# A change to a kernel

A Trainium2 kernel in raw Bass. Each change is traced through the code before it is run; then its result is given, and at the end why.

## The inputs

From the reference program:

~~~python
D_MODEL = 1024
BATCH = 1
SEQ = 128
DEPTH = 1
DEC_BATCH = 1
DEC_SEQ = 512
PAST_LEN = 128
GRID_W = 64
CHUNK = 128
GMLP_WIDTH = 1024
GMLP_GROUPS = 8
GMLP_GROUP_DIM = GMLP_WIDTH // GMLP_GROUPS
SSD_INNER = 2 * D_MODEL
SSD_HEADDIM = 64
SSD_HEADS = SSD_INNER // SSD_HEADDIM
SSD_GROUPS = 4
SSD_HPG = SSD_HEADS // SSD_GROUPS
SSD_STATE = 128
SSD_CONV = 5
SSD_CONV_CH = SSD_INNER + 2 * SSD_GROUPS * SSD_STATE
N_EXPERTS = 16
N_EXPERT_GROUPS = 4
EXPERTS_PER_GROUP = N_EXPERTS // N_EXPERT_GROUPS
TOP_K = 2
D_EXPERT = 512
N_MOD = 6
EPS = 1e-6
IN_PROJ_DIM = 2 * D_MODEL + 2 * GMLP_WIDTH + SSD_INNER + SSD_CONV_CH + 2 * SSD_HEADS
IN_SPLITS = (
    D_MODEL,
    2 * D_MODEL,
    2 * D_MODEL + GMLP_WIDTH,
    2 * D_MODEL + 2 * GMLP_WIDTH,
    2 * D_MODEL + 2 * GMLP_WIDTH + SSD_INNER,
    2 * D_MODEL + 2 * GMLP_WIDTH + SSD_INNER + SSD_CONV_CH,
    2 * D_MODEL + 2 * GMLP_WIDTH + SSD_INNER + SSD_CONV_CH + SSD_HEADS,
)
~~~

The reference program's inputs, by name, type and shape:

~~~text
x_prompt: float32 [1, 128, 1024]
x_sample: float32 [1, 512, 1024]
state_ssd: float32 [1, 1, 2, 32, 64, 128]
c: float32 [1, 1024]
c_ctx: float32 [1024]
w_mod: float32 [1, 1024, 6144]
b_mod: float32 [1, 6144]
norm1_w: float32 [1, 1024]
w_in: float32 [1, 1024, 9280]
gmlp_norm_w: float32 [1, 1024]
gmlp_ws: float32 [1, 8, 128, 128]
gmlp_bs: float32 [1, 8, 128]
conv_w: float32 [1, 5, 3072]
conv_b: float32 [1, 3072]
dt_bias: float32 [1, 2, 32]
a_log: float32 [1, 2, 32]
d_skip: float32 [1, 32]
ssd_norm_w: float32 [1, 2048]
w_branch_a: float32 [1, 1024, 1024]
w_branch_b: float32 [1, 2048, 1024]
w_out: float32 [1, 1024, 1024]
norm2_w: float32 [1, 1024]
router_w: float32 [1024, 16]
router_bias: float32 [16]
w_gate_e: float32 [1, 16, 1024, 512]
w_up_e: float32 [1, 16, 1024, 512]
w_down_e: float32 [1, 16, 512, 1024]
final_norm_w: float32 [1024]
~~~

## The kernel

This version passes the check below. Parts that the changes do not touch are left out, as marked.

~~~python
import concourse.bass as bass
from concourse import mybir
from contextlib import ExitStack
F32 = mybir.dt.float32
F32R = mybir.dt.float32r
BF16 = mybir.dt.bfloat16
I32 = mybir.dt.int32
U32 = mybir.dt.uint32
ALU = mybir.AluOpType
ACT = mybir.ActivationFunctionType
AX = mybir.AxisListType
P = 128
# ... lines 13 to 18 left out
G = 4
# ... lines 20 to 51 left out
        self.ps = ctx.enter_context(nc.psum_tensor("banks", [P, 8, 512], F32))
# ... lines 53 to 744 left out
def stage_ssd(kit, io, scr, out):
# ... lines 746 to 772 left out
    names = ("states_loaded", "sums_done", "exps_done", "scales_done", "sums_turned", "sums_taken", "sums_stored", "gaps_done", "decays_done", "rows_timed",
             "cb_done", "cb_masked", "matrix_ready", "off_done", "off_scaled", "y_done", "skip_ready", "y_steps", "rest_ready", "state_product",
             "state_carried", "context_state")
    (states_loaded, sums_done, exps_done, scales_done, sums_turned, sums_taken, sums_stored, gaps_done, decays_done, rows_timed,
     cb_done, cb_masked, matrix_ready, off_done, off_scaled, y_done, skip_ready, y_steps, rest_ready, state_product,
# ... lines 778 to 786 left out
    subs = [(c, g, q) for c in chunks for g in range(G) for q in range(2)]
    NS, N0 = len(subs), 8
# ... lines 789 to 795 left out
    x_at = {j: [] for j in range(NS)}
    for x in range(NX, NF):
        x_at[(x - NX) * 2 // 3].append(x)
    for x, (d, c, g) in enumerate(bwd):
        x_at[subs.index((c, g, 0))].append(NF + x)
# ... lines 801 to 814 left out
    for i in range(NP - EARLY):
        at_sub[i * NS // (NP - EARLY)] = EARLY + i
    with nc.Block() as block:
        @block.sync
        def _(sp):
# ... lines 820 to 825 left out
            def spread(j):
                c, g, q = subs[j]
# ... lines 828 to 842 left out
            for x, (d, c, g) in enumerate(ctx_states):
# ... lines 844 to 846 left out
            def store_piece(i):
                if i < 0:
                    return
                if i + 2 < NP:
                    load_piece(i + 2)
                sp.wait_ge(mod_taken, i + 1)
                if i + 2 < NP:
                    load_bias(i + 2)
                sp.dma_start(scr["mod"][:, P * i:P * (i + 1)], MR[0:2, i % 2, :]).then_inc(mod_stored[i % 2], 16)
            for i in range(EARLY):
                store_piece(i - 1)
            for j in range(NS):
                if j + SLOTS < NS:
                    spread(j + SLOTS)
                if j in at_sub:
                    store_piece(at_sub[j] - 1)
            store_piece(NP - 1)
            for j in range(2):
                sp.wait_ge(state_stored[j], 16 * NX // 2)
                sp.wait_ge(mod_stored[j], 16 * NP // 2)
        @block.gpsimd
        def _(pool):
            def time_rows(j):
                c, g, q = subs[j]
                if j >= 3:
                    pool.wait_ge(y_done, j - 2)
                hs = heads4(g, q).start
                rows = byhead(X[:, c, g * GW + q * 256:g * GW + (q + 1) * 256], 4)
                dt = DT[:, c, :].rearrange("p (d h) -> p d h", d=2)[:, :, hs:hs + 4]
                nc.gpsimd.tensor_tensor(XT[:, 2 * (j % 3):2 * (j % 3) + 2, :].rearrange("p d (h n) -> p d h n", h=4),
                                        rows.unsqueeze(1).broadcast_to([P, 2, 4, HD]),
                                        dt.unsqueeze(3).broadcast_to([P, 2, 4, HD]), ALU.mult).then_inc(rows_timed, 1)
            def finish_y(j):
                c, g, q = subs[j]
                pool.wait_ge(off_scaled, j - N0 + 1)
                pool.wait_ge(skip_ready, j + 1)
                nc.gpsimd.tensor_tensor(OF[:, j % 2, 1, :], YK[:, j % 2, :], OF[:, j % 2, 1, :], ALU.add).then_inc(rest_ready, 1)
                pool.wait_ge(y_steps, j + 1)
                pool.wait_ge(rest_ready, j - N0 + 1)
                nc.gpsimd.tensor_tensor(X[:, c, g * GW + q * 256:g * GW + (q + 1) * 256], V1[:, j % 2, :], OF[:, j % 2, 1, :],
                                        ALU.add).then_inc(y_whole, 1)
            pool.wait_ge(scales_done, 2)
            for x in range(0, NX, 2):
                weigh(pool, nc.gpsimd, x)
            time_rows(0)
            time_rows(1)
            pool.wait_ge(states_loaded, 48)
            for j, (c, g, q) in enumerate(subs):
                if 2 <= j < N0 + 2:
                    pool.wait_ge(y_steps, j - 1)
                nc.gpsimd.tensor_tensor(byhead(YK[:, j % 2, :], 4), byhead(X[:, c, g * GW + q * 256:g * GW + (q + 1) * 256], 4),
                                        DSK[:, heads4(g, q)].unsqueeze(2).broadcast_to([P, 4, HD]),
                                        ALU.mult).then_inc(skip_ready, 1)
                if j + 2 < NS:
                    time_rows(j + 2)
                for x in x_at[j]:
                    weigh(pool, nc.gpsimd, x)
                if j > N0:
                    finish_y(j - 1)
            finish_y(NS - 1)
        @block.tensor
        def _(pe):
            def state(x):
                d, c, g = states[x]
                pe.wait_ge(rows_weighed[x % 2], x // 2 + 1)
                if x >= NF:
                    pe.wait_ge(state_carried, x - NX)
                elif x >= NX + 2:
                    pe.wait_ge(state_carried, x - NX - 1)
                elif x >= 2:
                    pe.wait_ge(context_state, x - 1)
                b, bt = bank_of(x), Bt[:, c, g * P:(g + 1) * P]
                if x < NX:
                    for q in range(4):
                        last = nc.tensor.matmul(ps[:, b, q * P:(q + 1) * P], XD[:, x % 2, q * P:(q + 1) * P], bt,
                                                start=True, stop=True)
                else:
                    last = nc.tensor.matmul(ps[:, b, :], bt, XD[:, x % 2, :], start=True, stop=True)
                last.then_inc(state_product, 1)
            def prepare(j):
# ... lines 927 to 934 stand in the diff
                pe.wait_ge(mod_weights[i % 2], 16 * (i // 2 + 1))
                if i:
                    pe.wait_ge(mod_copied, i)
                else:
                    pe.wait_ge(exps_done, 4)
                for k in range(KD):
                    part = 32 * (k % 4)
                    last = nc.tensor.matmul(ps[part:part + 32, 0, 0:P], sc[:, k, :], WM[:, i % 2, k * P:(k + 1) * P],
                                            start=(k < 4), stop=(k >= 4))
                last.then_inc(mod_part, 1)
            def add_parts(i):
                pe.wait_ge(mod_copied, i + 1)
                if i:
                    pe.wait_ge(mod_taken, i)
                nc.tensor.matmul(ps[0:2, 1, 0:P], sel, MP[:, i % 2, :], start=True, stop=True).then_inc(mod_done, 1)
            for n, (mask, d) in enumerate(sums):
                o = ps[:, n // 3, (n % 3) * 160:(n % 3 + 1) * 160]
                last = nc.tensor.matmul(o, mask, A[:, :, 32 * d:32 * d + 32], start=True, stop=True)
            last.then_inc(sums_done, 1)
            for d, mask in ((0, le), (1, ge)):
                for c in range(NC):
                    o = ps[32 * d:32 * d + 32, 2 + c // 4, (c % 4) * P:(c % 4 + 1) * P]
                    last = nc.tensor.matmul(o, A[:, c, 32 * d:32 * d + 32], mask, start=True, stop=True)
            last.then_inc(sums_turned, 1)
            pe.wait_ge(cond_silu, 1)
            for x in range(NX):
                state(x)
                if x in early:
                    if early[x]:
                        add_parts(early[x] - 1)
                    modulate(early[x])
            pe.wait_ge(exps_done, 4)
            pe.wait_ge(sums_taken, 1)
            def off(j):
                c, g, q = subs[j]
                if not c:
                    return
                n = j - N0
                if n >= 2:
                    pe.wait_ge(off_scaled, n - 1)
                elif n == 0:
                    pe.wait_ge(states_loaded, 48)
                elif n == 1:
                    pe.wait_ge(state_carried, NF - NX)
                if c == 4:
                    pe.wait_ge(state_carried, 8 + g + 1)
                else:
                    pe.wait_ge(state_carried, NF - NX + 4 * (3 - c) + g + 1)
                ct = CT[:, g, c * P:(c + 1) * P]
                w4 = slice(g * GW + q * 256, g * GW + (q + 1) * 256)
# ... lines 985 to 994 stand in the diff
                pe.wait_ge(rows_timed, j + 1)
                pe.wait_ge(matrix_ready, j + 1)
                for h in range(4):
                    o = ps[:, 2 + j % 2, h * HD:(h + 1) * HD]
                    for d in range(2):
                        at = d * 512 + h * P
                        last = nc.tensor.matmul(o, E[:, j % SLOTS, at:at + P], XT[:, 2 * (j % 3) + d, h * HD:(h + 1) * HD],
                                                start=(d == 0), stop=(d == 1))
                last.then_inc(y_done, 1)
                for x in x_at[j]:
                    state(x)
                if j in at_sub:
                    add_parts(at_sub[j] - 1)
                    modulate(at_sub[j])
            add_parts(NP - 1)
        @block.scalar
        def _(act):
            act.wait_ge(cond_loaded, 16)
            act.wait_ge(sc_clear, 1)
            nc.scalar.activation(sc[:, :, 0:2], cond.rearrange("p (k s) -> p k s", s=2), ACT.Silu).then_inc(cond_silu, 1)
            act.wait_ge(sums_done, 1)
            act.wait_ge(sums_turned, 1)
            nc.scalar.activation(CS, ps[0:64, 2:4, :].rearrange("p a b -> p (a b)")[:, 0:T], ACT.Copy).then_inc(sums_taken, 1)
            act.wait_ge(sums_taken, 1)
            stored = scr["sums"][0].rearrange("(c s d h t) -> s d h c t", c=NC, s=2 * G, d=2, h=4)
            for d in range(2):
                for k in range(2 * G):
                    act.dma_start(stored[k, d], CS[32 * d + 4 * k:32 * d + 4 * k + 4, :].rearrange("h (c t) -> h c t", c=NC)).then_inc(sums_stored, 16)
            for n in range(2):
                nc.scalar.activation(NCS[:, n, :, :].rearrange("p c h -> p (c h)"), ps[:, n, 0:160],
                                     ACT.Copy).then_inc(exps_done, 1)
            for n in range(2):
                nc.scalar.activation(EX[:, 3 * n:3 * n + 3, :, :].rearrange("p a b c -> p (a b c)"), ps[:, n, 0:480],
                                     ACT.Exp).then_inc(exps_done, 1)
            for x in range(NX):
                act.wait_ge(state_product, x + 1)
                if x >= 2:
                    act.wait_ge(state_stored[x % 2], 16 * (x // 2))
                nc.scalar.activation(SO[:, x % 2, :], ps[:, bank_of(x), :], ACT.Copy).then_inc(context_state, 1)
            for j, (c, g, q) in enumerate(subs):
                act.wait_ge(sums_spread[j % SLOTS], 16 * (j // SLOTS + 1))
                e = E[:, j % SLOTS, :]
                for d in range(2):
                    for h in range(4):
                        n, at = heads4(g, q).start + h, d * 512 + h * P
                        nc.scalar.activation(e[:, at:at + P], e[:, at:at + P], ACT.Relu, scale=-1.0,
                                             bias=NCS[:, d, c, n:n + 1]).then_inc(gaps_done, 1)
                act.wait_ge(gaps_done, 8 * j + 8)
                nc.scalar.activation(e, e, ACT.Exp, scale=-1.0).then_inc(decays_done, 1)
            for j in range(2):
                act.wait_ge(state_stored[j], 16 * NX // 2)
        @block.vector
        def _(dve):
            nc.vector.memset(sc, 0.0).then_inc(sc_clear, 1)
            dve.wait_ge(exps_done, 4)
            for d in range(2):
                nc.vector.tensor_tensor(DD[:, d, :, :], DT[:, :, 32 * d:32 * d + 32], EX[:, 3 * d + 1, :, :],
                                        ALU.mult).then_inc(scales_done, 1)
            def carry(x):
                d, c, g = states[x]
                if d == 0:
                    src, dst = hF[:, c - 1, cols(g)], hF[:, c, cols(g)]
                else:
                    src, dst = hb(c)[:, cols(g)], hb(c - 1)[:, cols(g)]
                    if c < 4:
                        dve.wait_ge(y_done, 8 * (5 - c))
                dec = EX[:, 3 * d + 2, c, g * HPG:(g + 1) * HPG].unsqueeze(2).broadcast_to([P, HPG, HD])
                n = x - NX
                nc.vector.tensor_tensor(byhead(HT_[:, x % 2, :], HPG), byhead(src, HPG), dec, ALU.mult).then_inc(scales_done, 1)
                dve.wait_ge(scales_done, 3 + n)
                dve.wait_ge(state_product, x + 1)
                nc.vector.tensor_tensor(dst, HT_[:, x % 2, :], ps[:, bank_of(x), :], ALU.add).then_inc(state_carried, 1)
            def take_modulation(i):
                if i < 0:
                    return
                dve.wait_ge(mod_done, i + 1)
                if i >= 2:
                    dve.wait_ge(mod_stored[i % 2], 16 * (i // 2))
                dve.wait_ge(mod_bias[i % 2], 16 * (i // 2 + 1))
                nc.vector.tensor_tensor(MR[0:2, i % 2, :], ps[0:2, 1, 0:P], BM[0:2, i % 2, :], ALU.add).then_inc(mod_taken, 1)
            def take_part(i):
                take_modulation(i - 1)
                dve.wait_ge(mod_part, i + 1)
                nc.vector.tensor_copy(MP[:, i % 2, :], ps[:, 0, 0:P]).then_inc(mod_copied, 1)
            dve.wait_ge(scales_done, 2)
            for x in range(NX):
                if x % 2:
                    weigh(dve, nc.vector, x)
                if x in early:
                    take_part(early[x])
            dve.wait_ge(states_loaded, 48)
            def scale_off(j):
                c, g, q = subs[j]
                n = j - N0
                if n >= 2:
                    dve.wait_ge(y_whole, n - 1)
                elif n == 0:
                    for k in range(2):
                        dve.wait_ge(state_stored[k], 16 * NX // 2)
                dve.wait_ge(off_done, n + 1)
                scale = EX.rearrange("p (d a) c h -> p d a c h", d=2)[:, :, 0, c, heads4(g, q)]
                nc.vector.tensor_tensor(OF[:, j % 2, :, :].rearrange("p d (h n) -> p d h n", h=4),
                                        ps[:, 5 + j % 2, :].rearrange("p (d h n) -> p d h n", d=2, h=4),
                                        scale.unsqueeze(3).broadcast_to([P, 2, 4, HD]), ALU.mult).then_inc(off_scaled, 1)
            def take_y(j):
                c, g, q = subs[j]
                dve.wait_ge(y_done, j + 1)
                v = ps[:, 2 + j % 2, 0:256]
                if c:
                    dve.wait_ge(off_scaled, j - N0 + 1)
                    nc.vector.tensor_tensor(V1[:, j % 2, :], v, OF[:, j % 2, 0, :], ALU.add).then_inc(y_steps, 1)
                else:
                    dve.wait_ge(skip_ready, j + 1)
                    nc.vector.tensor_tensor(X[:, c, g * GW + q * 256:g * GW + (q + 1) * 256], v, YK[:, j % 2, :],
                                            ALU.add).then_inc(y_steps, 1)
            def masks(gi):
                dve.wait_ge(cb_done, gi + 1)
# ... lines 1112 to 1130 stand in the diff
                    carry(x)
                if j in at_sub:
                    take_part(at_sub[j])
            take_y(NS - 1)
            take_modulation(NP - 1)
def stage_norm_y(kit, stream, io, scr):
    nc, ps = kit.nc, kit.ps
    X = kit.at(O_X, NC, INNER)
    Z = [kit.at(O_HL + o, INNER) for o in (UNIT, 3 * UNIT)]
    hi, lo = kit.rnd(O_H, KI, T), kit.rnd(O_BC, KI, T)
    nw, ssq, rr = kit.at(O_TMP + 2560, KI), kit.at(O_TMP + 2580, NC * G), kit.at(O_TMP + 2600, NC * G)
    sq = kit.at(O_TMP + 2656, GW)
    ident = kit.const("ident")
    (s_in, s_y, s_ms, s_root, s_r, s_sq, s_tr, s_hi, s_lo) = (
        kit.sem("n_" + x) for x in ("in", "y", "mean", "root", "scaled", "squares", "turned", "hi", "lo"))
    s_z = [kit.sem(f"n_z{j}") for j in range(2)]
    w = stream.section(0)
    bank = lambda c, g: 4 * (c % 2) + g
    with nc.Block() as block:
        @block.sync
        def _(sp):
            for c in range(NC):
                if c >= 2:
                    sp.wait_ge(s_y, c - 1)
                sp.dma_start(Z[c % 2], scr["z"][c * P:(c + 1) * P, :]).then_inc(s_z[c % 2], 16)
                if c == 1:
                    sp.dma_start(nw, io["ssd_nw"]).then_inc(s_in, 16)
            for i in w.to_load():
                w.load(sp, i)
        @block.gpsimd
        def _(pool):
            pool.wait_ge(s_y, 1)
            for c in range(1, NC):
                pool.wait_ge(s_z[c % 2], 16 * (c // 2 + 1))
                nc.gpsimd.tensor_tensor(X[:, c, :], X[:, c, :], Z[c % 2], ALU.mult).then_inc(s_y, 1)
        @block.tensor
        def _(pe):
            for c in range(NC):
                for g in range(G):
                    pe.wait_ge(s_r, G * c + g + 1)
                    if c >= 2:
                        pe.wait_ge(s_lo, KI * (c - 2) + 4 * g + 4)
                    for q in range(4):
                        k = 4 * g + q
                        last = nc.tensor.transpose(ps[:, bank(c, g), q * P:(q + 1) * P], X[:, c, k * P:(k + 1) * P], ident)
                    last.then_inc(s_tr, 1)
        @block.scalar
        def _(act):
            def squares(c):
                act.wait_ge(s_y, c + 1)
                for g in range(G):
                    if c or g:
                        act.wait_ge(s_sq, G * c + g)
                    nc.scalar.activation(sq, X[:, c, g * GW:(g + 1) * GW], ACT.Square,
                                         accum_out=ssq[:, c * G + g:c * G + g + 1]).then_inc(s_sq, 1)
            def root(c):
                act.wait_ge(s_ms, 2 * c + 2)
                nc.scalar.activation(rr[:, c * G:(c + 1) * G], rr[:, c * G:(c + 1) * G], ACT.Sqrt).then_inc(s_root, 1)
            squares(0)
            root(0)
            act.wait_ge(s_in, 16)
            for c in range(NC):
                if c + 1 < NC:
                    squares(c + 1)
                for g in range(G):
                    act.wait_ge(s_tr, G * c + g + 1)
                    for q in range(4):
                        k = 4 * g + q
                        nc.scalar.activation(hi[:, k, c * P:(c + 1) * P], ps[:, bank(c, g), q * P:(q + 1) * P],
                                             ACT.Copy, scale=nw[:, k:k + 1]).then_inc(s_hi, 1)
                    if g == 1 and c + 1 < NC:
                        root(c + 1)
            w.split_hi(act, 0)
        @block.vector
        def _(dve):
            def mean(c):
                sl = slice(c * G, (c + 1) * G)
                dve.wait_ge(s_sq, G * (c + 1))
                nc.vector.tensor_scalar(ssq[:, sl], ssq[:, sl], 1.0 / GW, EPS, ALU.mult, ALU.add).then_inc(s_ms, 1)
                dve.wait_ge(s_ms, 2 * c + 1)
# ... lines 1211 to 1286 left out
def stage_out(kit, stream, io, scr, ex):
# ... lines 1288 to 1308 left out
    s_clear, s_rw, s_pick, s_cast, s_table, s_g2 = (kit.sem("o_" + v) for v in ("clear", "router_weights", "pick", "masks", "table", "gate"))
    with nc.Block() as block:
        @block.sync
        def _(sp):
            sp.dma_start(x2, scr["xp"].rearrange("(c p) d -> p c d", p=P)).then_inc(s_x, 16)
            for q, dst in enumerate((G1, S2, A2)):
# ... lines 1315 to 1466 left out
def stage_route(kit, io, scr, ex):
# ... lines 1468 to 1496 left out
    with nc.Block() as block:
# ... lines 1498 to 1511 left out
        def _(dve):
# ... lines 1513 to 1563 left out
            for k, m in enumerate((m1, m2)):
# ... lines 1565 to 1581 left out
            for k, m in enumerate((m1, m2)):
# ... lines 1583 to 1655 left out
def stage_experts(kit, io, scr, ex):
# ... lines 1657 to 1673 left out
    after = lambda u, j: (1, j) if u == 0 else (0, j.plus(1))
    before = lambda u, j: (1, j.plus(-1)) if u == 0 else (0, j)
    count = lambda u, j, more=0: j.times(2, u + 1 + more)
    zero = Pair(None, 0)
    with nc.Block() as block:
        @block.sync
        def _(sp):
# ... lines 1681 to 1706 left out
            for h, ready in enumerate((y_low, y_high)):
# ... lines 1708 to 2059 left out
~~~

## The check

Each version is built for the chip and then run in the instruction-level simulator with its race detector on. The run must end, and the outputs must be finite and agree with the reference within bounds. A version can fail by a data race, a semaphore race, a deadlock, NaN or inf, wrong values, a read of memory that it has not written, or a refusal by the build. The simulator fills memory that was never written with NaN and refuses most reads of bytes that still belong to an earlier tile. The race detector takes semaphore waits and drains, with what follows from them, as order. Queue order serves between TensorE's matmuls and transposes, except in the row-tile case below; on another engine it does not order a compute instruction's write after an earlier compute instruction's read, whatever the distance. It also counts as data races, when nothing orders them, two engines on one PSUM bank and 32-partition quadrant, reads included; two matmuls from different row tiles of one tiling mode into one bank and quadrant; and two Pool instructions in which different Q7 cores both read or both write the same 16 partitions, the cores being counted from each operand's start partition. A wait on an engine's compute instruction covers its earlier compute instructions. Most reads of SBUF or PSUM bytes last written under another tensor's name are refused, padding included.

## Change 1, to the kernel above

~~~diff
--- before.py
+++ after.py
@@ -927,8 +927,8 @@
                 c, g, q = subs[j]
                 if q == 0:
                     gi = j // 2
-                    if gi >= 2:
-                        pe.wait_ge(cb_masked, 2 * (gi - 1))
+                    if gi:
+                        pe.wait_ge(cb_masked, 2 * gi)
                     nc.tensor.matmul(ps[:, 4, (gi % 2) * P:(gi % 2 + 1) * P], BT[:, g, c * P:(c + 1) * P],
                                      CT[:, g, c * P:(c + 1) * P], start=True, stop=True).then_inc(cb_done, 1)
             def modulate(i):
@@ -985,10 +985,12 @@
                 nc.tensor.matmul(ps[:, 5 + j % 2, 0:256], ct, hF[:, c - 1, w4], start=True, stop=True)
                 nc.tensor.matmul(ps[:, 5 + j % 2, 256:512], ct, hb(c)[:, w4], start=True, stop=True).then_inc(off_done, 1)
             prepare(0)
+            prepare(1)
             off(0)
             for j, (c, g, q) in enumerate(subs):
+                if j + 2 < NS:
+                    prepare(j + 2)
                 if j + 1 < NS:
-                    prepare(j + 1)
                     off(j + 1)
                 if j >= 2:
                     pe.wait_ge(y_steps, j - 1)
@@ -1112,19 +1114,23 @@
                 src = ps[:, 4, (gi % 2) * P:(gi % 2 + 1) * P]
                 nc.vector.tensor_tensor(CB[:, gi % 2, 0, :], src, le, ALU.mult).then_inc(cb_masked, 1)
                 nc.vector.tensor_tensor(CB[:, gi % 2, 1, :], src, ge, ALU.mult).then_inc(cb_masked, 1)
-            masks(0)
-            for j, (c, g, q) in enumerate(subs):
+            def decay_product(j):
                 dve.wait_ge(cb_masked, 2 * (j // 2) + 2)
                 dve.wait_ge(decays_done, j + 1)
                 e = E[:, j % SLOTS, :].rearrange("p (d h t) -> p d h t", d=2, h=4)
                 nc.vector.tensor_tensor(e, e, CB[:, (j // 2) % 2, :, :].unsqueeze(2).broadcast_to([P, 2, 4, P]),
                                         ALU.mult).then_inc(matrix_ready, 1)
+            masks(0)
+            decay_product(0)
+            for j, (c, g, q) in enumerate(subs):
+                if j + 1 < NS:
+                    decay_product(j + 1)
                 if j:
                     take_y(j - 1)
                 if c:
                     scale_off(j)
-                if j % 2 and j + 1 < NS:
-                    masks((j + 1) // 2)
+                if j % 2 == 0 and j + 2 < NS:
+                    masks(j // 2 + 1)
                 for x in x_at[j - 1] if j else ():
                     if x >= NX + 4:
                         dve.wait_ge(state_carried, x - NX - 3)
~~~

### Trace

1. The hunks, in order.
 - `prepare`: the guard becomes `if gi:` with `pe.wait_ge(cb_masked, 2 * gi)`. It touches PSUM bank 4, halves `gi % 2`, and semaphores `cb_masked` and `cb_done`.
 - PE main loop: `prepare(1)` is added ahead of the loop. The loop now calls `prepare(j + 2)` instead of `prepare(j + 1)`, under its own bound, before `off(j + 1)`.
 - DVE: the product code becomes `decay_product(j)`, touching `E`, `CB`, `matrix_ready`, `decays_done`. Product 0 runs before the loop, and product j+1 opens iteration j.
 - DVE: `masks` moves from odd j, index (j+1)//2, to even j, index j//2+1.

2. Sizes. `ps[:, n, 0:160]` holds NC × 32 columns, so NC = 5 and NS = 5·4·2 = 40. With `N0 = 8`, and from the waits in `off` and `carry`, the chunk order is 0, 4, 3, 2, 1. gi = j//2 runs from 0 to 19.

3. Call counts. `prepare` acts only where q == 0. `prepare(0)` is gi 0 and `prepare(1)` does nothing. PE iteration 0 gives `prepare(2)` (gi 1), iteration 1 nothing, iteration 2 gi 2, iteration 36 `prepare(38)` (gi 19), iteration 37 nothing. That makes twenty `cb_done` increments. On DVE, `masks(0)` is followed by masks 1 at j=0, masks 2 at j=2, and masks 19 at j=36; j=38 fails `j + 2 < NS`. That makes twenty masks and forty `cb_masked` increments. Products: 0 before the loop, 1 to 39 at j = 0 to 38. All counts agree.

4. Can PE write bank 4 while DVE reads it? The halves share one bank and its quadrants, and the Trainium skill's PSUM page states that two engines on one bank and quadrant collide even at different addresses. `masks(gi)` starts with `dve.wait_ge(cb_done, gi + 1)`, so it follows matmul gi. Matmul gi+1 waits for `cb_masked` at 2(gi+1), the second increment of `masks(gi)`. Traced: matmul 0; masks 0 takes `cb_masked` to 2; matmul 1 waits for 2; masks 1 takes it to 4; matmul 2 waits for 4; matmul 19 waits for 38. The two engines alternate strictly. This also covers the WAR on the same half two groups back. Each matmul has `start=True, stop=True`, so cleared bits harm no open group.

5. Is a `CB` half rewritten while an older product still reads it? DVE queue order does not order a write after an earlier read, so a semaphore path is needed. At even j, `masks(j//2+1)` writes the half of group j/2−1, whose readers are products j−2 and j−1. Earlier in the same iteration `take_y(j - 1)` waits for `y_done` at j. The PE increment for sub j−1 comes after `pe.wait_ge(matrix_ready, j)`, so products 0 to j−1 have completed. At j=2, `take_y(1)` waits for `y_done` 2, which stands behind `matrix_ready` 2, so products 0 and 1 are done before masks 2 writes half 0. At j=36, `take_y(35)` covers products 34 and 35. Products j and j+1 use the other half. The `y_done` wait closes this.

6. Does each product see its own mask? `decay_product(j)` waits for `cb_masked` at 2·(j//2)+2. Product 1 at j=0 needs 2, from masks 0. Product 2 at j=1 needs 4, from masks 1 at the end of iteration 0. Product 38 at j=37 needs 40, from masks 19 at j=36. The writer always stands earlier on DVE and the wait supplies RAW completion. `decays_done` at j+1 orders the ACT Exp before the in-place product. PE reads `E` only after `matrix_ready` j+1.

7. `E` slot reuse. The refill is in `spread`, whose waits and `SLOTS` are left out. The change makes products earlier relative to `take_y`, and leaves `spread` and the PE read of `E` alone. Product j+1 writes the slot that ACT filled for sub j+1; a PE read of that slot's previous tenant must precede the refill, and hence the Exp, for the passing version already. No new access pair arises here.

8. Could the earlier product wait close a cycle? At DVE iteration j, product j+1 needs Exp j+1, thus `spread(j+1)`, which most plausibly waits for y of sub j+1−SLOTS. Take the tight case SLOTS = 2, y of sub j−1. PE iteration j−1 needs from DVE, apart from the carries of step 9:
 - `prepare(j+1)`: masks of group (j−1)/2 when j is odd, issued at DVE iteration j−3 or before the loop;
 - `off(j)`: `scale_off(j-2)`, issued at iteration j−2;
 - `y_steps` j−2: `take_y(j-3)`;
 - `matrix_ready` j: product j−1.
 All stand before product j+1 on DVE.

9. The carries in `off` are the special place. `off(9)`, in PE iteration 8, waits for `state_carried` NF−NX. The `c == 4` count 8+g+1 reaches 12 and hF chunks 1 to 3 give 12 forward carries. `x_at` puts them at 2k//3, the last at 7, so its carry is in DVE iteration 8, behind product 9. Product 9 needs, with SLOTS = 2, y of sub 7. That is PE iteration 7, whose `off(8)` waits for 9 carries; DVE iteration 7 has already made 11. No cycle. Later backward states sit eight subs ahead of their use in `off`.

10. Does the moved `masks` block? At even j it needs `prepare(j+2)` at the head of PE iteration j, so PE must finish the tail of iteration j−1. There, `state(x)` for `x_at[j-1]` waits for the carry of x−2, which lies in `x_at[j-2]` or earlier, made in DVE iteration j−1 or earlier. For x ≥ NF all carries before x are needed: NF sits at sub 8 and NF−1 at sub 7, carried in DVE iteration 8, while masks at j=10 comes later. `add_parts` and `modulate` in that tail need `take_part` of the previous piece, issued in DVE iteration j−2 or earlier. Pool's weighing of `x_at[j-1]` is preceded by `time_rows(j + 1)` on `y_done` j−1 and `finish_y(j-3)` on `take_y(j-3)`. All are met; the body of `weigh` is left out and unchanged.

11. The sync queue stalls in `store_piece(at_sub[j] - 1)` until `take_modulation` at the end of DVE iteration j. `spread(j + SLOTS)` goes out before it. Product j+1 needs `spread(j+1)`, issued in sync iteration j+1−SLOTS, behind stores of iteration j−SLOTS or earlier, all taken by finished DVE iterations. No cycle.

12. Other DVE buffers. `V1` and `OF` keep their waits, `y_whole` n−1 in `scale_off` and `off_scaled` in `take_y`, and `scale_off(j-1)` still precedes `take_y(j - 1)`. `BT` and `CT` are only read, one iteration earlier than before, in a phase where `prepare(0)` reads them already. `bank_of` is left out; the two-deep waits for forward states and the `off(9)` wait indicate banks apart from 4, and bank 4 was already in use across these iterations.

13. No operand shape or dtype changes, and no semaphore gains a second incrementing engine. The riskiest new access is the matmul of group gi+1 into bank 4 one sub earlier, closed by `pe.wait_ge(cb_masked, 2 * gi)`; next comes the `CB` rewrite, closed by the `y_done` wait in `take_y(j - 1)`. The forecast is a pass, with the unseen `spread` waits as the remaining doubt.

Verdict before the run: it passes the check (chance of passing: 88 in 100).

### Result

The version passed the check. It also gave the right result on a Trainium2 chip.

## Why change 1 passed

A near version failed with a data race:

~~~text
PsumBankConflict: PSUM bank conflict (core 0): DVE READ(banks) and the earlier PE WRITE(banks) both use PSUM bank 4, partitions 0-31, and nothing orders them: the earlier instruction is PE instruction #3756 and engine DVE is only synchronized with PE instructions through #3755.
Prior Instruction I-6143 :  PE Matmult out=[dt.float32@banks_set+2176:[[4096, 128], [1, 128]]] in=[dt.float32@words_20480_28160_54_set+3200:[[7680, 128], [1, 128]], dt.float32@words_20480_28160_54_set+640:[[7680, 128], [1, 128]]] start_tensor_calc=True stop_tensor_calc=True tile_size=(128, 128) tile_position=(0, 0)  update:S[s_cb_done]++1
[cut]
~~~

From that version to this one:

~~~diff
--- before.py
+++ after.py
@@ -928,6 +928,6 @@
                 if q == 0:
                     gi = j // 2
-                    if gi >= 2:
-                        pe.wait_ge(cb_masked, 2 * (gi - 1))
+                    if gi:
+                        pe.wait_ge(cb_masked, 2 * gi)
                     nc.tensor.matmul(ps[:, 4, (gi % 2) * P:(gi % 2 + 1) * P], BT[:, g, c * P:(c + 1) * P],
                                      CT[:, g, c * P:(c + 1) * P], start=True, stop=True).then_inc(cb_done, 1)
~~~

Bank 4 was most exposed. The two halves chosen by `gi % 2` share the bank and its quadrants. The check counts two engines there as a data race, and the Trainium skill's PSUM page says different addresses in one bank and quadrant still collide.

DVE's mask reads of group gi follow matmul gi through `dve.wait_ge(cb_done, gi + 1)`. Matmul gi+1 follows both reads through `pe.wait_ge(cb_masked, 2 * gi)`, evaluated with its own index.

Before the change the guard was looser: matmul gi waited only for the masks of group gi−2. The reads of group gi−1 were covered indirectly, because `prepare(j + 1)` stood behind the previous sub's `matrix_ready` wait, whose product needs those masks. Calling `prepare(j + 2)` one sub sooner loses that cover.

The near version has the early call with the old guard. Its message names a PE write at word 2176 = 4·512 + 128, the odd half of bank 4, updating `s_cb_done`, and DVE synchronized only through #3755. The operand offsets 3200 and 640 fit gi = 1, so the DVE read is likely in `masks(0)`, with #3755 the matmul of gi 0. The guard is the only difference between the two versions.

The trace in hindsight. The forecast was right. Step 4 decided it: its alternation 2, 4, up to 38 recounts correctly, and the near version's message is the conflict it excludes. Step 5's `CB` closure also holds: products 0 to j−1 are covered by `y_done` at j. Steps 7 and 8 rested on the left-out waits of `spread` and a guessed `SLOTS` = 2; step 10 left `weigh` unseen, and step 12 inferred the banks of `bank_of`. The pass settles those doubts for the simulator, and the stated chip run gave the right result.

To carry over. When a PE write to one half of a PSUM bank is issued earlier, check which wait orders it after the other engine's reads of the other half; an indirect wait such as `matrix_ready` may no longer stand in front of it.
